# Two-layer trunk: FFNs, gated linear attention, differential attention and convolution

A Trainium2 kernel in raw Bass, and a series of changes to it. Each change is traced through the code, then its result is given.

Each pass of `Fori(0, DEPTH)` runs one layer on 256 tokens: a feed-forward block, a mixing block of gated linear attention, differential attention and a 31-tap convolution, a second feed-forward block, and a gated per-layer embedding product. SP streams 93 weight units per layer through a ring of three `raw` buffers, ScalarE copies each into `whi`, VectorE writes the remainder into `wlo`, and TensorE multiplies from both. Activations are transposed through PSUM and split into high and low parts in the same way. Semaphores, most of them wrapped in `Signal`, order the engines: `raw_ready`, `hi_ready`, `lo_ready` and `w_used` carry each weight unit around the ring, `tp_full`, `tp_hi` and `tp_lo` carry each transposed block that is split in two, and `x_half` counts updates of the residual `X`. `Signal` counts grow by a fixed amount per layer, so their waits in the layer loop are a layer multiple plus a position.

## The inputs

The reference program's inputs, by name, type and shape:

~~~text
x: float32 [1, 256, 1024]
p: float32 [2, 1, 256, 256]
ffn1_norm: float32 [2, 1024]
ffn1_w_gate: float32 [2, 1024, 2816]
ffn1_w_up: float32 [2, 1024, 2816]
ffn1_w_down: float32 [2, 2816, 1024]
mix_norm: float32 [2, 1024]
w_in: float32 [2, 1024, 2848]
w_out: float32 [2, 1024, 1024]
gla_gk_up_f: float32 [2, 16, 128]
gla_gk_bias_f: float32 [2, 128]
gla_gk_up_b: float32 [2, 16, 128]
gla_gk_bias_b: float32 [2, 128]
gla_out_norm: float32 [2, 64]
diff_q_norm: float32 [2, 64]
diff_k_norm: float32 [2, 64]
diff_lambda: float32 [2, 4, 64]
diff_out_norm: float32 [2, 128]
rel_bias: float32 [32, 4, 2]
conv_dw_w: float32 [2, 31, 256]
conv_dw_b: float32 [2, 256]
conv_norm_g: float32 [2, 256]
conv_norm_b: float32 [2, 256]
ffn2_norm: float32 [2, 1024]
ffn2_w_gate: float32 [2, 1024, 2816]
ffn2_w_up: float32 [2, 1024, 2816]
ffn2_w_down: float32 [2, 2816, 1024]
ple_norm: float32 [2, 1024]
ple_w_gate: float32 [2, 1024, 1024]
ple_w_proj: float32 [2, 256, 1024]
~~~

## The kernel

This version passes the check below. Parts that the changes do not touch are left out, as marked.

~~~python
from contextlib import ExitStack
import numpy as np
import concourse.bass as bass
from concourse import mybir
P = 128
DEPTH, SEQ, D = 2, 256, 1024
D_FF, D_IN, PLE_DIM = 2816, 2848, 256
TOKS = SEQ // P
KD = D // P
HEADS, DK, DV, CHUNK = 4, 32, 64, 64
DIFF_DQK, DIFF_DV = 64, 128
CONV_K, CONV_PAD = 31, 15
BUCKETS, MAX_DISTANCE = 32, 128
EPS = 1e-6
C_Q, C_K, C_V, C_O, C_LOW, C_DQ, C_DK, C_DV, C_CA, C_CG = 0, 128, 256, 512, 768, 800, 1312, 1824, 2336, 2592
GROUPS = [(C_CA, 512), (C_DQ, 512), (C_DK, 512), (C_DQ // 2, C_DQ // 2), (C_Q, C_DQ // 2), (C_DV, 512)]
S_CW, S_CB, S_CG, S_CBETA = 0, 62, 64, 66
S_GBF, S_GBB, S_GGLA, S_GQ, S_GK, S_GDIFF, S_ONE_LAM, S_LAM, S_LP, S_UP = 68, 69, 70, 71, 72, 73, 74, 75, 76, 332
S_N = 588
K_ID, K_ONE, K_EPS, K_ONE1, K_N = 0, 128, 256, 257, 258
M_BM, M_RST, M_TRI, M_N = 0, 256, 768, 1280
I_HOT, I_REL, I_N = 0, 512, 520
REL_N = 2 * SEQ - 1
WIN = P + SEQ
RING = 3
CHUNKS = D_FF // 256
DOWN = [3, 3, 3, 3, 3, 3, 4]
U_FFN = (0, 52)
U_IN, U_OUT, U_PP, U_PG = 36, 48, 88, 89
UNITS = 93
F_NORM = (0, 15, 22, 37, 41)
F_HT = (4, 26)
F_Y = 19
FILLS = 41
ACT_STEPS = 2
DVE_STEPS = 37
TAPS_AT = [4, 2, 4, 3, 1, 3, 2, 1, 1, 3]
TAPS_PE = (5, 2)
def trunk(nc, x, pt, gains, small, consts, masks, rel, w_gate, w_up, w_down, w_in, w_out, ple_gate, ple_proj, out,
          steps=None):
    f32, f32r, u32 = mybir.dt.float32, mybir.dt.float32r, mybir.dt.uint32
    ALU, ACT, AX = mybir.AluOpType, mybir.ActivationFunctionType, mybir.AxisListType
    act_steps, dve_steps = steps or (ACT_STEPS, DVE_STEPS)
    counted = {}
    scratch = nc.dram_tensor("rel_scratch", (8, P, 512), f32, kind="Internal")
# ... lines 46 to 56 left out
    X = place("X", [P, TOKS, D])
# ... lines 58 to 62 left out
    HT = [place(f"HT{s}", [P, D_FF // P, SEQ], f32r) for s in ("hi", "lo")]
    XS = place("XS", [P, TOKS, 512])
    ACC = XS
    SQ = place("SQ", [P, TOKS, 512])
    h_at = at[0]
    H = place("H", [P, 3, TOKS, 256])
    SG = place("SG", [P, TOKS, 256])
    GB = place("GB", [P, D])
    PT = place("PT", [P, 2, SEQ])
    PTS = [place(f"PT{s}", [P, 2, SEQ], f32r) for s in ("hi", "lo")]
    SM = place("SM", [P, S_N])
    CN = place("CN", [P, K_N])
    CM = place("CM", [P, M_N])
    wb_at = at[0]
    WB = place("WB", [P, 8, WIN])
    U = place("U", [P, 2, SEQ + 2 * CONV_PAD])
    STAT = place("STAT", [P, 128])
    assert at[0] <= 229344, at[0]
    PJ = place("PJ", [P, TOKS, D_IN], offset=ht_at)
    g_at = ht_at + 4 * TOKS * D_IN
    QK = place("QK", [P, 2, SEQ], offset=g_at)
    B = place("B", [P, 2, SEQ], offset=g_at + 2048)
    GA = place("GA", [P, 2, SEQ], offset=g_at + 2 * 2048)
    EP = place("EP", [P, 2, SEQ], offset=g_at + 3 * 2048)
    EN = place("EN", [P, 2, SEQ], offset=g_at + 4 * 2048)
    KET = place("KET", [P, 4, P], offset=g_at + 5 * 2048)
    LOW = place("LOW", [32, SEQ], offset=g_at + 6 * 2048)
    ST = place("ST", [P, 2, 3, 256], offset=g_at + 6 * 2048 + 1024)
    TG = place("TG", [P, 2, 256], offset=g_at + 6 * 2048 + 1024 + 6144)
    assert g_at + 6 * 2048 + 1024 + 6144 + 2048 <= ht_at + 2 * 4 * (D_FF // P) * SEQ
    VR = place("VR", [P, SEQ], offset=g_at + 4 * 2048)[:]
    AS = [place(f"AS{h}", [P, 512], offset=a0_at + 2048 * h) for h in range(4)]
    YC = place("YC", [P, 2, SEQ], offset=a0_at + 8192)
    DIAG = [place("DIAG0", [P, 2 * TAPS_PE[0], P], offset=g_at), place("DIAG1", [P, 2 * TAPS_PE[1], P], offset=a0_at + 10240)]
    assert TAPS_PE[0] <= 6 and TAPS_PE[1] <= 6 and sum(TAPS_AT) + sum(TAPS_PE) == CONV_K
    QT, KT = (place(n, [P, 4, SEQ], offset=a1_at + 8192 * i) for i, n in enumerate(("QT", "KT")))
    WT = [place(f"WT{i}", [P, 512], offset=a1_at + 8192 * i + 4096) for i in (0, 1)]
    SP = place("SP", [P, 2, 4, SEQ], offset=h_at)
    ON = place("ON", [BUCKETS, I_N], offset=wb_at)
    RT = place("RT", [8, 512], offset=wb_at + 4096)
    ident = CN[:, K_ID:K_ID + P]
    SS = STAT[:, 0:4]
    MS = STAT[:, 4:6]
    RS = STAT[:, 6:8]
    TT = STAT[:, 8:16]
    DC = STAT[:, 16:24]
    QS = STAT[:, 24:40]
    KS = STAT[:, 40:56]
    MX = STAT[:, 56:60]
    NX = STAT[:, 60:64]
    SUMS = STAT[:, 64:80]
    RC = STAT[:, 80:96]
    CF = STAT[:, 96:98]
    NLAM = STAT[:, 98:99]
    LE = STAT[:, 99:101]
    YS = STAT[:, 104:112]
    ZS = STAT[:, 112:120]
    LD = STAT[:, 120:122]
    bank = [nc.alloc_psum_tensor(f"bank{i}", [P, 512], f32) for i in range(8)]
    with ExitStack() as ctx:
        class Signal:
            def __init__(self, name, per_layer, primed=0):
                self.sem = ctx.enter_context(nc.semaphore(name))
                self.per_layer, self.primed = per_layer, primed
            def at(self, layer, n):
                return layer * self.per_layer + (self.primed + n)
        passed = {e: ctx.enter_context(nc.semaphore(f"passed_{e}")) for e in ("sp", "pool", "dve")}
        raw_ready = [Signal(f"raw_ready{i}", 32 * (UNITS // RING)) for i in range(RING)]
        hi_ready = Signal("hi_ready", UNITS)
        lo_ready = Signal("lo_ready", UNITS, RING)
        w_used = Signal("w_used", UNITS, RING)
        x_loaded = ctx.enter_context(nc.semaphore("x_loaded"))
        x_rest_loaded = ctx.enter_context(nc.semaphore("x_rest_loaded"))
        const_loaded = ctx.enter_context(nc.semaphore("const_loaded"))
        once_loaded = ctx.enter_context(nc.semaphore("once_loaded"))
        rel_stored = ctx.enter_context(nc.semaphore("rel_stored"))
        rel_loaded = ctx.enter_context(nc.semaphore("rel_loaded"))
        masks_loaded = ctx.enter_context(nc.semaphore("masks_loaded"))
        rel_psum = ctx.enter_context(nc.semaphore("rel_psum"))
        rt_copied = ctx.enter_context(nc.semaphore("rt_copied"))
        y_stored = ctx.enter_context(nc.semaphore("y_stored"))
# ... lines 144 to 235 left out
        OUT_K = ((0, 1, 6, 7), (2, 3, 4, 5))
# ... lines 237 to 246 left out
        STATES = [((0, 0), (0, 2)), ((1, 2),), ((0, 1), (1, 1)), ((1, 3),)]
        PAIR = [(0, 1), (2, 3), (6, 7)]
        G_PAIR = [PAIR[1], PAIR[0]]
        def xhalf(half):
            return slice(512 * half, 512 * half + 512)
        def n_gu(f, c):
            return f * (CHUNKS + 2 + 8) + c
        N_DOWN = (CHUNKS, 2 * CHUNKS + 10)
        N_IN, N_OUT = CHUNKS + 2, CHUNKS + 8
        N_PG = 2 * CHUNKS + 12
        ENDS = {1: [(N_DOWN[0] + h, U_FFN[0] + 22 + 7 * h + 6) for h in (0, 1)],
# ... lines 258 to 260 left out
        ACC_PAIR = {1: (PAIR[2], PAIR[0]), 2: (PAIR[0], PAIR[1]), 3: (PAIR[2], PAIR[1]), 4: (PAIR[1], PAIR[1])}
        PP_PAIR = (PAIR[0], PAIR[2])
        def product_done(layer, n_first, last_unit, tok):
            if tok == 0:
                return gemm_tok0.sem, gemm_tok0.at(layer, n_first + 1)
            return w_used.sem, w_used.at(layer, last_unit + 1)
        block = ctx.enter_context(nc.Block())
        @block.sync
        def _(sp):
            sp.dma_start(CN[:], consts).then_inc(const_loaded, 16)
            sp.dma_start(X[:, :, xhalf(0)], x[:, :, xhalf(0)]).then_inc(x_loaded, 16)
            layer = 0
            def load(us, i, pieces):
                sp.wait_ge(lo_ready.sem, lo_ready.at(layer, 6 * i + (us + 1 - RING)))
                sp.sem_inc(passed["sp"], 1)
                for dst, src in pieces:
                    sp.dma_start(dst, src).then_inc(raw_ready[us % RING].sem, 16)
            def slot(us, k, n):
                return raw[us % RING][:, 0:k * n].rearrange("p (k n) -> p k n", k=k)
            def chunk(cs, i, u0, row):
                n0 = 768 * i + 256 * cs
                for kh in (0, 1):
                    s = slot(u0 + kh, 4, 512)
                    load(u0 + kh, i, [(s[:, :, 0:256], wg_v[row, :, 4 * kh:4 * kh + 4, bass.ds(n0, 256)]),
                                      (s[:, :, 256:512], wu_v[row, :, 4 * kh:4 * kh + 4, bass.ds(n0, 256)])])
            chunk(0, 0, 0, layer)
            sp.dma_start(X[:, :, xhalf(1)], x[:, :, xhalf(1)]).then_inc(x_rest_loaded, 16)
            with sp.Fori(0, DEPTH) as layer:
                def ffn(f):
                    row, u0 = DEPTH * f + layer, U_FFN[f]
                    if f:
                        chunk(0, 0, u0, row)
# ... lines 293 to 328 left out
            for half in (0, 1):
                for tok in (0, 1):
                    sp.wait_ge(x_half.sem, x_half.at(DEPTH - 1, 12 + 2 * half + tok + 1))
                    sp.dma_start(out[:, tok, xhalf(half)], X[:, tok, xhalf(half)]).then_inc(y_stored, 16)
            sp.wait_ge(y_stored, 64)
        @block.gpsimd
        def _(pool):
            pool.dma_start(ON[:], rel).then_inc(once_loaded, 16)
            pool.dma_start(GB[:], gains[0:1, :].partition_broadcast(P)).then_inc(gain_ready.sem, 16)
            pool.wait_ge(rt_copied, 1)
            pool.wait_ge(hi_ready.sem, 20)
            pool.dma_start(scratch.ap(), RT[:].unsqueeze(1).to_broadcast([8, P, 512])).then_inc(rel_stored, 16)
            pool.wait_ge(rel_stored, 16)
            pool.dma_start(WB[:], bass.AP(scratch, P - 1, [[511, P], [512 * P, 8], [1, WIN]])).then_inc(rel_loaded, 16)
            pool.dma_start(CM[:], masks).then_inc(masks_loaded, 16)
            with pool.Fori(0, DEPTH) as layer:
                pool.wait_ge(x_half.sem, x_half.at(layer, 0))
                pool.dma_start(SM[:], small[layer]).then_inc(small_ready.sem, 16)
                pool.dma_start(PT[:], pt[layer]).then_inc(pt_ready.sem, 16)
                for q in (1, 2, 3, 4):
                    pool.wait_ge(xs_ready.sem, xs_ready.at(layer, 4 * q))
                    pool.dma_start(GB[:], gains[bass.ds(4 * layer + q, 1), :].partition_broadcast(P)).then_inc(gain_ready.sem, 16)
                    if q == 1:
                        pool.wait_ge(w_used.sem, w_used.at(layer, U_OUT))
                        pool.sem_inc(passed["pool"], 1)
                        for h in range(4):
                            nc.gpsimd.memset(AS[h][:], 0.0).then_inc(as_zero.sem, 1)
        @block.scalar
        def _(act):
# ... lines 358 to 363 left out
            def link(ins):
                chain[0] += 1
                ins.then_inc(act_step.sem, 1)
                act.wait_ge(act_step.sem, act_step.at(layer, chain[0]))
            def split(u, i=0):
                act.wait_ge(w_used.sem, w_used.at(layer, 6 * i + (u + 1 - RING)))
                act.wait_ge(raw_ready[u % RING].sem, raw_ready[u % RING].at(layer, 64 * i + 32 * (u // RING + 1)))
                n = unit_words[u]
                nc.scalar.activation(whi[u % RING][:, 0:n], raw[u % RING][:, 0:n], ACT.Copy).then_inc(hi_ready.sem, 1)
            def fill_hi(dst, n, b, gain=1.0):
                act.wait_ge(tp_full.sem, tp_full.at(layer, n + 1))
                src = bank[b][:]
                if len(dst.shape) == 3:
                    src = src.rearrange("p (k t) -> p k t", k=dst.shape[1])
                nc.scalar.activation(dst, src, ACT.Copy, scale=gain).then_inc(tp_hi.sem, 1)
            def norm_fill(q, j, A):
                half, tok = j // 2, j % 2
                fill_hi(A[0][:, 4 * half:4 * half + 4, P * tok:P * tok + P], F_NORM[q] + j, 4 + tok)
            def square(q, half, tok):
                act.wait_ge(x_half.sem, x_half.at(layer, 4 * q - 4 + (2 * half + tok + 1) if q else 0))
                if q:
                    act.wait_ge(rstd_ready.sem, rstd_ready.at(layer, q))
                if 4 * q + 2 * half + tok >= 2:
                    act.wait_ge(sq_done.sem, sq_done.at(layer, 4 * q + 2 * half + tok - 1))
                nc.scalar.activation(SQ[:, tok, :], X[:, tok, xhalf(half)], ACT.Square,
                                     accum_out=SS[:, 2 * tok + half:2 * tok + half + 1]).then_inc(sq_done.sem, 1)
            for tok in (0, 1):
                norm_fill(0, tok, A0)
            split(0)
            split(1)
            with act.Fori(0, DEPTH) as layer:
                def head(q, A, u):
                    norm_fill(q, 2, A)
                    norm_fill(q, 3, A)
                    split(u)
                    if q == 0:
                        act.wait_ge(x_rest_loaded, 16)
                    square(q, 1, 0)
                    square(q, 1, 1)
                def head_sqrt(q):
                    act.wait_ge(ms_ready.sem, ms_ready.at(layer, q + 1))
                    nc.scalar.activation(MS, MS, ACT.Sqrt).then_inc(sd_ready.sem, 1)
                def silu(f, c, i=0):
                    for tok in (0, 1):
                        act.wait_ge(*product_done(layer, 3 * i + n_gu(f, c), 6 * i + U_FFN[f] + 2 * c + 1, tok))
                        act.wait_ge(h_ready.sem, h_ready.at(layer, 6 * i + (2 * (f * CHUNKS + c - 1) + tok + 1)))
                        nc.scalar.activation(SG[:, tok, :], bank[PAIR[c % 3][tok]][:, 0:256], ACT.Silu,
                                             scale=RS[:, tok:tok + 1]).then_inc(silu_ready.sem, 1)
                def ht_fill(f, c, i=0):
                    fill_hi(HT[0][:, bass.ds(6 * i + 2 * c, 2), :], 3 * i + (F_HT[f] + c), 4)
                def ffn(f, next_A):
                    q, u0 = 2 * f, U_FFN[f]
                    def chunk(cs, i):
                        split(u0 + 2 * cs + 2, i)
                        silu(f, cs - 1, i)
                        split(u0 + 2 * cs + 3, i)
                        ht_fill(f, cs - 1, i)
# ... lines 421 to 458 left out
                def sqrt_qk(i):
                    act.wait_ge(dqk_ms.sem, dqk_ms.at(layer, i + 1))
                    S_ = (QS, KS)[i]
# ... lines 462 to 467 left out
                def softmax(h):
                    act.wait_ge(sc_biased.sem, sc_biased.at(layer, h + 1))
                    for j in range(4):
                        ins = nc.scalar.activation(SP[:, h % 2, j, :], SP[:, h % 2, j, :], ACT.Exp, bias=NX[:, j:j + 1],
                                                   accum_out=SUMS[:, 4 * h + j:4 * h + j + 1])
                    ins.then_inc(p_ready.sem, 1)
                def wT_copy(h):
                    act.wait_ge(wT_psum.sem, wT_psum.at(layer, h + 1))
                    if h >= 2:
                        act.wait_ge(o_psum.sem, o_psum.at(layer, h - 1))
                    nc.scalar.activation(WT[h % 2][:], bank[5][:], ACT.Copy).then_inc(wT_ready.sem, 1)
# ... lines 479 to 546 left out
                act.wait_ge(ket_T.sem, ket_T.at(layer, 1))
                nc.scalar.activation(KET[:].rearrange("p a b -> p (a b)"), bank[4][:], ACT.Copy).then_inc(ket_ready.sem, 1)
                diagonals(0)
                softmax(2)
                wT_copy(1)
                diagonals(1)
                softmax(3)
                split(49)
                split(50)
                for t in (0, 1):
                    act.wait_ge(gla_o.sem, gla_o.at(layer, t + 1))
                    nc.scalar.activation(SQ[:, 1, 256 * t:256 * t + 256], bank[2 + t][:, 0:256], ACT.Square).then_inc(gla_sq.sem, 1)
                    if t == 0:
                        act.wait_ge(ln_centred.sem, ln_centred.at(layer, 1))
                        nc.scalar.activation(SQ[:, 0, :], ACC[:, 0, :], ACT.Square).then_inc(ln_sq.sem, 1)
                act.wait_ge(ln_var.sem, ln_var.at(layer, 1))
                nc.scalar.activation(VR, bank[4][:, SEQ:2 * SEQ], ACT.Sqrt, bias=eps).then_inc(ln_sd.sem, 1)
                act.wait_ge(gla_ms.sem, gla_ms.at(layer, 1))
                nc.scalar.activation(YS, YS, ACT.Sqrt).then_inc(gla_sd.sem, 1)
                wT_copy(2)
                fill_hi(A1[0][:, 0:2, :], F_Y, 4, SM[:, S_GGLA:S_GGLA + 1])
                wT_copy(3)
                act.wait_ge(ln_y.sem, ln_y.at(layer, 1))
                for ct in (0, 1):
                    ins = nc.scalar.activation(YC[:, ct, :], ACC[:, 0, SEQ * ct:SEQ * ct + SEQ], ACT.Identity,
                                               scale=SM[:, S_CG + ct:S_CG + ct + 1],
                                               bias=SM[:, S_CBETA + ct:S_CBETA + ct + 1])
                link(ins)
                yc = YC[:].rearrange("p a b -> p (a b)")
                nc.scalar.activation(ACC[:, 0, :], yc, ACT.Tanh, scale=0.5).then_inc(conv_tanh.sem, 1)
                act.wait_ge(o_scaled.sem, o_scaled.at(layer, 1))
                for t in (0, 1):
                    ins = nc.scalar.activation(SQ[:, t, :], PJ[:, t, C_DQ:C_DQ + 512], ACT.Square)
                ins.then_inc(o_sq.sem, 1)
                act.wait_ge(conv_act.sem, conv_act.at(layer, 1))
                nc.scalar.activation(A1[0][:, 6:8, :].rearrange("p a b -> p (a b)"), yc, ACT.Copy).then_inc(conv_hi.sem, 1)
                act.wait_ge(o_ms.sem, o_ms.at(layer, 1))
                nc.scalar.activation(ZS, ZS, ACT.Sqrt).then_inc(o_sd.sem, 1)
                fill_hi(A1[0][:, 2:4, :], F_Y + 1, 5, SM[:, S_GDIFF:S_GDIFF + 1])
                fill_hi(A1[0][:, 4:6, :], F_Y + 2, 6, SM[:, S_GDIFF:S_GDIFF + 1])
# ... lines 587 to 594 left out
                act.wait_ge(pt_ready.sem, pt_ready.at(layer, 16))
                act.wait_ge(w_used.sem, w_used.at(layer, U_FFN[1] + 22 + 12))
                nc.scalar.activation(PTS[0][:], PT[:], ACT.Copy).then_inc(pt_hi.sem, 1)
                head(3, A1, 90)
                split(91)
                head_sqrt(3)
                for half in (0, 1):
                    for tok in (0, 1):
                        act.wait_ge(*product_done(layer, N_PG + half, U_PG + 2 * half + 1, tok))
                        if half == 0 and tok == 0:
                            act.wait_ge(rstd_ready.sem, rstd_ready.at(layer, 4))
                        nc.scalar.activation(SQ[:, tok, :], bank[ACC_PAIR[4][half][tok]][:], ACT.Tanh,
                                             scale=RS[:, tok:tok + 1]).then_inc(pg_tanh.sem, 1)
                    if half == 0:
                        split(92)
                        act.wait_ge(x_half.sem, x_half.at(layer, 14))
                        split(UNITS)
                        for tok in (0, 1):
                            norm_fill(4, tok, A0)
                        split(UNITS + 1)
                counted["act"] = chain[0]
        @block.vector
        def _(dve):
            nc.vector.memset(U[:], 0.0)
            dve.wait_ge(x_loaded, 16)
            nc.vector.memset(STAT[:, 122:123], 0.0).then_inc(x_half.sem, 1)
            nc.vector.memset(STAT[:, 123:124], 0.0).then_inc(xs_ready.sem, 1)
            nc.vector.memset(STAT[:, 124:125], 0.0).then_inc(tp_lo.sem, 1)
            nc.vector.memset(STAT[:, 125:126], 0.0).then_inc(lo_ready.sem, RING)
            nc.vector.memset(STAT[:, 126:127], 0.0).then_inc(h_ready.sem, 6)
            layer = 0
            chain = [0]
# ... lines 627 to 630 left out
            def split(u, i=0):
                dve.wait_ge(hi_ready.sem, hi_ready.at(layer, 6 * i + (u + 1)))
                n = unit_words[u]
                nc.vector.tensor_tensor(wlo[u % RING][:, 0:n], raw[u % RING][:, 0:n],
                                        whi[u % RING][:, 0:n].bitcast(f32), ALU.subtract).then_inc(lo_ready.sem, 1)
            def fill_lo(hi, lo, n, b, gain=None):
                dve.wait_ge(tp_hi.sem, tp_hi.at(layer, n + 1))
                src = bank[b][:]
                if len(lo.shape) == 3:
                    src = src.rearrange("p (k t) -> p k t", k=lo.shape[1])
                if gain is None:
                    ins = nc.vector.tensor_tensor(lo, src, hi.bitcast(f32), ALU.subtract)
                else:
                    ins = nc.vector.scalar_tensor_tensor(lo, src, gain, hi.bitcast(f32), ALU.mult, ALU.subtract)
                ins.then_inc(tp_lo.sem, 1)
            def norm_fill(q, j, A):
                half, tok = j // 2, j % 2
                v = [a[:, 4 * half:4 * half + 4, P * tok:P * tok + P] for a in A]
                fill_lo(v[0], v[1], F_NORM[q] + j, 4 + tok)
            def update(q, half, tok):
                first, last_unit = ENDS[q][half]
                dve.wait_ge(*product_done(layer, first, last_unit, tok))
                xv = X[:, tok, xhalf(half)]
                nc.vector.scalar_tensor_tensor(xv, bank[ACC_PAIR[q][half][tok]][:], 1.0 if q == 2 else 0.5, xv,
                                               ALU.mult, ALU.add).then_inc(x_half.sem, 1)
            def scaled(q, half, tok):
                if half == 0 and tok == 0:
                    dve.wait_ge(gain_ready.sem, gain_ready.at(layer, 16 * q))
                dve.wait_ge(x_half.sem, x_half.at(layer, 4 * q - 4 + 2 * half + tok + 1 if q else 0))
                if half:
                    dve.wait_ge(tp_full.sem, tp_full.at(layer, F_NORM[q] + tok + 1))
                nc.vector.tensor_tensor(XS[:, tok, :], X[:, tok, xhalf(half)], GB[:, xhalf(half)],
                                        ALU.mult).then_inc(xs_ready.sem, 1)
            scaled(0, 0, 0)
            scaled(0, 0, 1)
            norm_fill(0, 0, A0)
            norm_fill(0, 1, A0)
            split(0)
            split(1)
            with dve.Fori(0, DEPTH) as layer:
                def head(q, A, u):
                    if q == 0:
                        dve.wait_ge(x_rest_loaded, 16)
                    for tok in (0, 1):
                        if q:
                            update(q, 1, tok)
                        scaled(q, 1, tok)
                    if q == 2:
                        split(53)
                    for tok in (0, 1):
                        norm_fill(q, 2 + tok, A)
                    split(u)
                    dve.wait_ge(sq_done.sem, sq_done.at(layer, 4 * q + 4))
                    ss = SS.rearrange("p (t h) -> p t h", t=2)
                    link(nc.vector.tensor_tensor(MS, ss[:, :, 0], ss[:, :, 1], ALU.add))
                    nc.vector.tensor_scalar(MS, MS, 1 / D, EPS, ALU.mult, ALU.add).then_inc(ms_ready.sem, 1)
                def head_rstd(q):
                    dve.wait_ge(sd_ready.sem, sd_ready.at(layer, q + 1))
                    if q < 3:
                        nc.vector.reciprocal(RS, MS).then_inc(rstd_ready.sem, 1)
                    else:
                        link(nc.vector.reciprocal(RS, MS))
                        nc.vector.tensor_scalar(RS, RS, 0.5, None, ALU.mult).then_inc(rstd_ready.sem, 1)
# ... lines 694 to 699 left out
                def ht_fill(f, c, i=0):
                    v = [a[:, bass.ds(6 * i + 2 * c, 2), :] for a in HT]
                    fill_lo(v[0], v[1], 3 * i + (F_HT[f] + c), 4)
                def ffn(f, next_A):
                    q, u0 = 2 * f, U_FFN[f]
                    def chunk(cs, i):
                        split(u0 + 2 * cs + 2, i)
                        hidden(f, cs - 1, i)
                        split(u0 + 2 * cs + 3, i)
                        ht_fill(f, cs - 1, i)
# ... lines 710 to 745 left out
                def ms_qk(i):
                    dve.wait_ge(dqk_sq.sem, dqk_sq.at(layer, i + 1))
                    S_ = (QS, KS)[i]
                    link(nc.vector.tensor_reduce(S_, SQ[:].rearrange("p t (g d) -> p (t g) d", d=DIFF_DQK), AX.X, ALU.add))
                    nc.vector.tensor_scalar(S_, S_, 1 / DIFF_DQK, EPS, ALU.mult, ALU.add).then_inc(dqk_ms.sem, 1)
                def norm_qk(i, c0):
                    dve.wait_ge(dqk_sd.sem, dqk_sd.at(layer, i + 1))
                    S_ = (QS, KS)[i]
# ... lines 754 to 773 left out
                def masked(h):
                    dve.wait_ge(gla_sc.sem, gla_sc.at(layer, h + 1))
                    dve.wait_ge(as_zero.sem, as_zero.at(layer, h + 1))
                    dve.sem_inc(passed["dve"], 1)
                    nc.vector.copy_predicated(AS[h][:], CM[:, M_TRI:M_TRI + 512].bitcast(u32),
                                              bank[(2, 3, 0, 1)[h]][:]).then_inc(gla_a.sem, 1)
# ... lines 780 to 806 left out
                def b2(b):
                    return bank[b][:].rearrange("p (a e) -> p a e", a=2)
# ... lines 809 to 872 left out
                biased(2)
                conv(TAPS_AT[8])
                for h in range(4):
                    masked(h)
                biased(3)
                combine(2)
                st = ST[:].rearrange("p d s e -> p (d s) e")
                for i, b in enumerate((2, 3, 0, 1)):
                    dve.wait_ge(ds_psum.sem, ds_psum.at(layer, i + 1))
                    slots = [3 * d + n - d for d, n in STATES[i]]
                    if len(slots) == 2:
                        ins = nc.vector.tensor_tensor(st[:, slots[0]:slots[1] + 1:slots[1] - slots[0], :], b2(b), bm2, ALU.mult)
                    else:
                        ins = nc.vector.tensor_tensor(st[:, slots[0], :], bank[b][:, 0:256], bm, ALU.mult)
                    ins.then_inc(ds_read.sem, 1)
                dve.wait_ge(ds_read.sem, ds_read.at(layer, 4))
                for dst, src, n in ((1, 0, 1), (2, 1, 2)):
                    nc.vector.scalar_tensor_tensor(ST[:, 0, dst, :], ST[:, 0, src, :], DC[:, n:n + 1], ST[:, 0, dst, :],
                                                   ALU.mult, ALU.add)
                    nb = 3 - n
                    ins = nc.vector.scalar_tensor_tensor(ST[:, 1, 2 - dst, :], ST[:, 1, 2 - src, :],
# ... lines 894 to 899 left out
                dve.wait_ge(conv_pe.sem, conv_pe.at(layer, 1))
                dve.wait_ge(conv_step.sem, conv_step.at(layer, 2 * sum(TAPS_AT)))
                nc.vector.tensor_tensor(ACC[:, 0, :], ACC[:, 0, :], bank[4][:], ALU.add).then_inc(conv_step.sem, 1)
                dve.wait_ge(ln_mean.sem, ln_mean.at(layer, 1))
                a2 = ACC[:, 0, :].rearrange("p (c t) -> p c t", c=2)
                nc.vector.tensor_tensor(a2, a2, bank[4][:, 0:SEQ].unsqueeze(1).to_broadcast([P, 2, SEQ]),
                                        ALU.subtract).then_inc(ln_centred.sem, 1)
                split(49)
                dve.wait_ge(gla_sq.sem, gla_sq.at(layer, 2))
# ... lines 909 to 917 left out
                for t in (0, 1):
                    v = PJ[:, t, 0:256].rearrange("p (h e) -> p h e", h=4)
                    ins = nc.vector.tensor_tensor(v, v, YS[:, 4 * t:4 * t + 4].unsqueeze(2).to_broadcast([P, 4, DV]), ALU.mult)
                ins.then_inc(gla_y.sem, 1)
                dve.wait_ge(ln_sd.sem, ln_sd.at(layer, 1))
                nc.vector.reciprocal(VR, VR).then_inc(ln_rstd.sem, 1)
                dve.wait_ge(ln_rstd.sem, ln_rstd.at(layer, 1))
                nc.vector.tensor_tensor(a2, a2, VR.unsqueeze(1).to_broadcast([P, 2, SEQ]),
                                        ALU.mult).then_inc(ln_y.sem, 1)
                gg = [A1[s][:, 0:2, :] for s in (0, 1)]
                fill_lo(gg[0], gg[1], F_Y, 4, SM[:, S_GGLA:S_GGLA + 1])
                dve.wait_ge(o_psum.sem, o_psum.at(layer, 4))
                rc = RC.rearrange("p (h m t) -> p h m t", h=4, m=2)
                for t in (0, 1):
                    v = PJ[:, t, C_DQ:C_DQ + 512].rearrange("p (h e) -> p h e", h=4)
                    ins = nc.vector.tensor_tensor(v, bank[6 + t][:].rearrange("p (h e) -> p h e", h=4),
                                                  rc[:, :, 0, t:t + 1].to_broadcast([P, 4, DIFF_DV]), ALU.mult)
# ... lines 935 to 944 left out
                lo6 = A1[1][:, 6:8, :].rearrange("p a b -> p (a b)")
                nc.vector.tensor_tensor(lo6, yc, hi6.bitcast(f32), ALU.subtract).then_inc(conv_lo.sem, 1)
                dve.wait_ge(o_sd.sem, o_sd.at(layer, 1))
                link(nc.vector.reciprocal(ZS, ZS))
# ... lines 949 to 966 left out
                dve.wait_ge(pt_hi.sem, pt_hi.at(layer, 1))
                nc.vector.tensor_tensor(PTS[1][:], PT[:], PTS[0][:].bitcast(f32), ALU.subtract).then_inc(pt_lo.sem, 1)
                head(3, A1, 90)
                split(91)
                head_rstd(3)
                for half in (0, 1):
                    for tok in (0, 1):
                        dve.wait_ge(pg_tanh.sem, pg_tanh.at(layer, 2 * half + tok + 1))
                        if half == 0 and tok == 0:
                            dve.wait_ge(w_used.sem, w_used.at(layer, U_PP + 1))
                        nc.vector.scalar_tensor_tensor(SQ[:, tok, :], SQ[:, tok, :], 1.0, bank[PP_PAIR[half][tok]][:],
                                                       ALU.add, ALU.mult).then_inc(pg_mul.sem, 1)
                        dve.wait_ge(pg_mul.sem, pg_mul.at(layer, 2 * half + tok + 1))
                        xv = X[:, tok, xhalf(half)]
                        nc.vector.scalar_tensor_tensor(xv, SQ[:, tok, :], 0.5, xv, ALU.mult, ALU.add).then_inc(x_half.sem, 1)
                    if half == 0:
                        split(92)
                        scaled(4, 0, 0)
                        scaled(4, 0, 1)
                        split(UNITS)
                        norm_fill(4, 0, A0)
                        norm_fill(4, 1, A0)
                        split(UNITS + 1)
                counted["dve"] = chain[0]
        @block.tensor
        def _(pe):
            pe.wait_ge(once_loaded, 16)
            nc.tensor.matmul(bank[0][0:8, :], ON[0:BUCKETS, I_REL:I_REL + 8], ON[0:BUCKETS, I_HOT:I_HOT + 512],
                             start=True, stop=True).then_inc(rel_psum, 1)
            pe.wait_ge(const_loaded, 16)
            nc.tensor.matmul(bank[4][:, 0:P], ident, ident, start=True, stop=True).then_inc(w_used.sem, RING)
            layer = 0
            def product(out, a, k, tok, slot, j, n, n_cols, first, last, col=0):
                t = slice(P * tok, P * tok + P)
                c = slice(n * j + col, n * j + col + n_cols)
# ... lines 1002 to 1004 left out
            def unit_tok0(u, a, ks, pair, first, last, n=512, i=0):
                pe.wait_ge(lo_ready.sem, lo_ready.at(layer, 6 * i + (u + 1)))
                for j, k in enumerate(ks):
                    ins = product(bank[pair[0]][:, 0:n], a, k, 0, u % RING, j, n, n,
                                  first and j == 0, last and j == len(ks) - 1)
                if last:
                    ins.then_inc(gemm_tok0.sem, 1)
            def unit_tok1(u, a, ks, pair, first, last, n=512):
                for j, k in enumerate(ks):
                    ins = product(bank[pair[1]][:, 0:n], a, k, 1, u % RING, j, n, n,
                                  first and j == 0, last and j == len(ks) - 1)
                ins.then_inc(w_used.sem, 1)
            def unit(*args):
                unit_tok0(*args)
                unit_tok1(*args)
# ... lines 1020 to 1024 left out
            def norm_fill(q, j):
                tok = j % 2
                pe.wait_ge(xs_ready.sem, xs_ready.at(layer, 4 * q + j + 1))
                fill(F_NORM[q] + j, 4 + tok, [XS[:, tok, P * k:P * k + P] for k in range(4)], 1 if j else 0)
            norm_fill(0, 0)
            norm_fill(0, 1)
            with pe.Fori(0, DEPTH) as layer:
                def ht_fill(f, c, i=0):
                    pe.wait_ge(h_ready.sem, h_ready.at(layer, 6 * i + (2 * (f * CHUNKS + c) + 2)))
                    fill(3 * i + (F_HT[f] + c), 4, [H[:, c % 3, tok, P * ft:P * ft + P] for ft in (0, 1) for tok in (0, 1)], 0)
                def half_head(q):
                    norm_fill(q, 2)
                    norm_fill(q, 3)
                def ffn(f):
# ... lines 1039 to 1057 left out
                    for half in (0, 1):
                        k0 = 0
                        pair = ACC_PAIR[q + 1][half]
                        for d, n in enumerate(DOWN):
                            u = u0 + 22 + 7 * half + d
                            if half == 0:
                                pe.wait_ge(tp_lo.sem, tp_lo.at(layer, F_HT[f] + (k0 + n - 1) // 2 + 1))
                            if d == 0:
                                pe.wait_ge(h_ready.sem, h_ready.at(layer, 2 * (f * CHUNKS + (8, 9 + f)[half]) + 2))
                            unit(u, HT, range(k0, k0 + n), pair, d == 0, d == 6)
                            k0 += n
                            if half == 0 and d == 0:
                                ht_fill(f, CHUNKS - 1)
                            if half == 1 and d == 1:
                                norm_fill(q + 1, 0)
                            if half == 1 and d == 2:
                                norm_fill(q + 1, 1)
                ffn(0)
                def group(g):
                    n = GROUPS[g][1]
                    pair = G_PAIR[g % 2]
                    if g == 0:
                        pe.wait_ge(h_ready.sem, h_ready.at(layer, 2 * CHUNKS))
                        pe.wait_ge(tp_lo.sem, tp_lo.at(layer, F_NORM[1] + 2))
                    if g == 1:
# ... lines 1083 to 1119 left out
                def transpose_w(h):
                    pe.wait_ge(w_ready.sem, w_ready.at(layer, h + 1))
                    if h == 0:
                        pe.wait_ge(z_min.sem, z_min.at(layer, 1))
                    else:
                        pe.wait_ge(wT_ready.sem, wT_ready.at(layer, h))
                    transposes(5, [SP[:, h % 2, t, P * kt:P * kt + P] for kt in (0, 1) for t in (0, 1)], wT_psum)
                def values(h):
                    pe.wait_ge(wT_ready.sem, wT_ready.at(layer, h + 1))
                    for t in (0, 1):
                        for kt in (0, 1):
                            ins = nc.tensor.matmul(bank[6 + t][:, DIFF_DV * h:DIFF_DV * h + DIFF_DV],
                                                   WT[h % 2][:, P * (2 * kt + t):P * (2 * kt + t) + P],
                                                   PJ[:, kt, C_DV + DIFF_DV * h:C_DV + DIFF_DV * h + DIFF_DV],
                                                   start=kt == 0, stop=kt == 1)
                    ins.then_inc(o_psum.sem, 1)
                def conv_taps(i):
                    pe.wait_ge(diag_ready.sem, diag_ready.at(layer, i + 1))
                    for j in range(TAPS_PE[i]):
                        tap = sum(TAPS_AT) + i * TAPS_PE[0] + j
                        for ct in (0, 1):
                            ins = nc.tensor.matmul(bank[4][:, SEQ * ct:SEQ * ct + SEQ], DIAG[i][:, 2 * j + ct, :],
                                                   U[:, ct, tap:tap + SEQ], start=i == 0 and j == 0 and ct == 0,
                                                   stop=i == 1 and j == TAPS_PE[1] - 1, skip_group_check=True)
                    if i == 1:
                        ins.then_inc(conv_pe.sem, 1)
# ... lines 1146 to 1186 left out
                    if h == 2:
                        pe.wait_ge(proj_ready.sem, proj_ready.at(layer, 12))
                    gla_scores(h)
                transpose_w(1)
                diff_scores(3)
                pe.wait_ge(ket_ready.sem, ket_ready.at(layer, 1))
                for i, b in enumerate((2, 3, 0, 1)):
                    pe.wait_ge(gla_a.sem, gla_a.at(layer, i + 1))
                    for j, (d, n) in enumerate(STATES[i]):
                        tok, r = n // 2, slice(CHUNK * (n % 2), CHUNK * (n % 2) + CHUNK)
                        ins = nc.tensor.matmul(bank[b][:, 256 * j:256 * j + 256], KET[r, 2 * d + tok, :],
                                               PJ[r, tok, C_V:C_V + 256], start=True, stop=True)
                    ins.then_inc(ds_psum.sem, 1)
                conv_taps(0)
                conv_taps(1)
                ones = CN[:, K_ONE:K_ONE + P]
                pe.wait_ge(st_ready.sem, st_ready.at(layer, 1))
                for tok in (0, 1):
# ... lines 1205 to 1238 left out
                def gla_part(half):
                    pe.wait_ge(lo_ready.sem, lo_ready.at(layer, U_OUT + half + 1))
                    for tok in (0, 1):
                        for j in (0, 1):
                            product(bank[OUT_PAIR[half][tok]][:], A1, j, tok, (U_OUT + half) % RING, j, 512, 512,
                                    j == 0, False)
                def conv_part(half):
                    for tok in (0, 1):
                        for j in (2, 3):
                            ins = product(bank[OUT_PAIR[half][tok]][:], A1, 4 + j, tok, (U_OUT + half) % RING, j, 512, 512,
                                          False, False)
                    ins.then_inc(w_used.sem, 1)
                OUT_PAIR = ACC_PAIR[2]
                pe.wait_ge(tp_lo.sem, tp_lo.at(layer, F_Y + 1))
                values(3)
                gla_part(0)
                gla_part(1)
                pe.wait_ge(conv_lo.sem, conv_lo.at(layer, 1))
                conv_part(0)
                pe.wait_ge(o_y.sem, o_y.at(layer, 1))
                for i, b in enumerate((5, 6)):
                    fill(F_Y + 1 + i, b, [PJ[:, tok, C_DQ + P * (2 * i + h):C_DQ + P * (2 * i + h) + P]
                                          for h in (0, 1) for tok in (0, 1)], i)
                conv_part(1)
                pe.wait_ge(tp_lo.sem, tp_lo.at(layer, F_Y + 3))
                unit(50, A1, OUT_K[1], OUT_PAIR[0], False, True)
                unit_tok0(51, A1, OUT_K[1], OUT_PAIR[1], False, True)
# ... lines 1266 to 1268 left out
                ffn(1)
                pe.wait_ge(lo_ready.sem, lo_ready.at(layer, U_PP + 1))
                pe.wait_ge(pt_lo.sem, pt_lo.at(layer, 1))
                pe.wait_ge(x_half.sem, x_half.at(layer, 10))
                for half in (0, 1):
                    for tok in (0, 1):
                        for k in (0, 1):
                            ins = product(bank[PP_PAIR[half][tok]][:], PTS, k, tok, U_PP % RING, k, 1024, 512,
                                          k == 0, k == 1, 512 * half)
                            if half == 1 and tok == 1 and k == 1:
                                ins.then_inc(w_used.sem, 1)
                half_head(3)
                pe.wait_ge(tp_lo.sem, tp_lo.at(layer, F_NORM[3] + 2))
                unit(89, A1, range(4), PAIR[1], True, False)
                pe.wait_ge(tp_lo.sem, tp_lo.at(layer, F_NORM[3] + 4))
                unit(90, A1, range(4, 8), PAIR[1], False, True)
                pe.wait_ge(pg_tanh.sem, pg_tanh.at(layer, 1))
                unit_tok0(91, A1, range(4), PAIR[1], True, False)
                pe.wait_ge(pg_tanh.sem, pg_tanh.at(layer, 2))
                unit_tok1(91, A1, range(4), PAIR[1], True, False)
                norm_fill(4, 0)
                norm_fill(4, 1)
                unit(92, A1, range(4, 8), PAIR[1], False, True)
    return counted
def bucket_one_hot():
    rel = np.arange(REL_N) - (SEQ - 1)
# ... lines 1295 to 1301 left out
def kernel(x, p, ffn1_norm, ffn1_w_gate, ffn1_w_up, ffn1_w_down, mix_norm, w_in, w_out,
# ... lines 1303 to 1310 left out
    A = np.asarray
# ... lines 1312 to 1316 left out
    for col, v in ((S_GGLA, gla_out_norm), (S_GQ, diff_q_norm), (S_GK, diff_k_norm), (S_GDIFF, diff_out_norm)):
        small[:, :, col] = np.tile(A(v), (1, P // A(v).shape[1]))
# ... lines 1319 to 1350 left out
    def build(steps):
        nc = bacc.Bacc("TRN2", target_bir_lowering=False, num_devices=1)
        args = [nc.dram_tensor(n, v.shape, mybir.dt.from_np(v.dtype), kind="ExternalInput").ap() for n, v in inputs.items()]
        args.append(nc.dram_tensor("out", (P, TOKS, D), mybir.dt.float32, kind="ExternalOutput").ap())
# ... lines 1355 to 1362 left out
~~~

## The check

Each version is built for the chip and then run in the instruction-level simulator with its race detector on. The run must end, and the outputs must be finite and agree with the reference within bounds. A version can fail by a data race (a PSUM bank conflict among them), a semaphore race, a deadlock, NaN or inf, wrong values, a read of memory that it has not written, or a refusal by the build. The simulator fills memory that was never written with NaN and refuses most reads of bytes that still belong to an earlier tile.

## Change 1, to the kernel above

~~~diff
--- before.py
+++ after.py
@@ -1282,10 +1282,8 @@
                 unit(89, A1, range(4), PAIR[1], True, False)
                 pe.wait_ge(tp_lo.sem, tp_lo.at(layer, F_NORM[3] + 4))
                 unit(90, A1, range(4, 8), PAIR[1], False, True)
-                pe.wait_ge(pg_tanh.sem, pg_tanh.at(layer, 1))
-                unit_tok0(91, A1, range(4), PAIR[1], True, False)
                 pe.wait_ge(pg_tanh.sem, pg_tanh.at(layer, 2))
-                unit_tok1(91, A1, range(4), PAIR[1], True, False)
+                unit(91, A1, range(4), PAIR[1], True, False)
                 norm_fill(4, 0)
                 norm_fill(4, 1)
                 unit(92, A1, range(4, 8), PAIR[1], False, True)
~~~

The change replaces the separate `pg_tanh` waits before `unit_tok0(91, ...)` and `unit_tok1(91, ...)` with one wait for the second count, followed by `unit(91, ...)`. Two things are to be checked: whether `pg_tanh` can reach its second count before any product of unit 91 is issued, and whether both banks of `PAIR[1]` have been read by the tanh steps before unit 91 overwrites them.

On the scalar engine, half 0's two tanh steps wait for `product_done(layer, N_PG + half, U_PG + 2 * half + 1, tok)`, whose last unit is 90. Token 0 waits for the `gemm_tok0` increment of `unit(90, ...)`, and token 1 for `w_used` at count 91 of the layer, which that unit's `unit_tok1` supplies. Token 0 also waits for `rstd_ready` at 4, from `head_rstd(3)`, which stands before the vector engine's first `pg_tanh` wait. Both steps precede the scalar engine's `split(92)`. `pg_tanh` therefore reaches 2 with unit 90 as the last product it needs.

`ACC_PAIR[4]` is `(PAIR[1], PAIR[1])`, so the token 0 step reads bank 2 and the token 1 step bank 3, and each adds one on completion. The wait for 2 now stands before `unit(91, ...)`, so both reads are over before either bank is restarted. The vector engine's step reads the `PP_PAIR` banks 0, 1, 6 and 7. `unit` calls `unit_tok0` and then `unit_tok1`, so unit 91 still adds one to `w_used`.

Verdict: it passes the check.

Result: the version passed the check.

## Change 2, to the kernel above

~~~diff
--- before.py
+++ after.py
@@ -34,7 +34,7 @@
 FILLS = 41
 ACT_STEPS = 2
 DVE_STEPS = 37
-TAPS_AT = [4, 2, 4, 3, 1, 3, 2, 1, 1, 3]
+TAPS_AT = [5, 2, 4, 3, 1, 3, 2, 1, 1, 2]
 TAPS_PE = (5, 2)
 def trunk(nc, x, pt, gains, small, consts, masks, rel, w_gate, w_up, w_down, w_in, w_out, ple_gate, ple_proj, out,
           steps=None):
@@ -132,6 +132,7 @@
         lo_ready = Signal("lo_ready", UNITS, RING)
         w_used = Signal("w_used", UNITS, RING)
         x_loaded = ctx.enter_context(nc.semaphore("x_loaded"))
+        gain_rest_loaded = ctx.enter_context(nc.semaphore("gain_rest_loaded"))
         x_rest_loaded = ctx.enter_context(nc.semaphore("x_rest_loaded"))
         const_loaded = ctx.enter_context(nc.semaphore("const_loaded"))
         once_loaded = ctx.enter_context(nc.semaphore("once_loaded"))
@@ -334,7 +335,9 @@
         @block.gpsimd
         def _(pool):
             pool.dma_start(ON[:], rel).then_inc(once_loaded, 16)
-            pool.dma_start(GB[:], gains[0:1, :].partition_broadcast(P)).then_inc(gain_ready.sem, 16)
+            pool.dma_start(GB[:, xhalf(0)], gains[0:1, xhalf(0)].partition_broadcast(P)).then_inc(gain_ready.sem, 16)
+            pool.wait_ge(raw_ready[0].sem, 32)
+            pool.dma_start(GB[:, xhalf(1)], gains[0:1, xhalf(1)].partition_broadcast(P)).then_inc(gain_rest_loaded, 16)
             pool.wait_ge(rt_copied, 1)
             pool.wait_ge(hi_ready.sem, 20)
             pool.dma_start(scratch.ap(), RT[:].unsqueeze(1).to_broadcast([8, P, 512])).then_inc(rel_stored, 16)
@@ -553,6 +556,7 @@
                 softmax(3)
                 split(49)
                 split(50)
+                nc.scalar.activation(STAT[:, 101:102], eps, ACT.Sqrt)
                 for t in (0, 1):
                     act.wait_ge(gla_o.sem, gla_o.at(layer, t + 1))
                     nc.scalar.activation(SQ[:, 1, 256 * t:256 * t + 256], bank[2 + t][:, 0:256], ACT.Square).then_inc(gla_sq.sem, 1)
@@ -563,6 +567,7 @@
                 nc.scalar.activation(VR, bank[4][:, SEQ:2 * SEQ], ACT.Sqrt, bias=eps).then_inc(ln_sd.sem, 1)
                 act.wait_ge(gla_ms.sem, gla_ms.at(layer, 1))
                 nc.scalar.activation(YS, YS, ACT.Sqrt).then_inc(gla_sd.sem, 1)
+                nc.scalar.activation(STAT[:, 102:103], eps, ACT.Tanh)
                 wT_copy(2)
                 fill_hi(A1[0][:, 0:2, :], F_Y, 4, SM[:, S_GGLA:S_GGLA + 1])
                 wT_copy(3)
@@ -671,6 +676,7 @@
                 def head(q, A, u):
                     if q == 0:
                         dve.wait_ge(x_rest_loaded, 16)
+                        dve.wait_ge(gain_rest_loaded, 16)
                     for tok in (0, 1):
                         if q:
                             update(q, 1, tok)
@@ -921,11 +927,11 @@
                 ins.then_inc(gla_y.sem, 1)
                 dve.wait_ge(ln_sd.sem, ln_sd.at(layer, 1))
                 nc.vector.reciprocal(VR, VR).then_inc(ln_rstd.sem, 1)
+                gg = [A1[s][:, 0:2, :] for s in (0, 1)]
+                fill_lo(gg[0], gg[1], F_Y, 4, SM[:, S_GGLA:S_GGLA + 1])
                 dve.wait_ge(ln_rstd.sem, ln_rstd.at(layer, 1))
                 nc.vector.tensor_tensor(a2, a2, VR.unsqueeze(1).to_broadcast([P, 2, SEQ]),
                                         ALU.mult).then_inc(ln_y.sem, 1)
-                gg = [A1[s][:, 0:2, :] for s in (0, 1)]
-                fill_lo(gg[0], gg[1], F_Y, 4, SM[:, S_GGLA:S_GGLA + 1])
                 dve.wait_ge(o_psum.sem, o_psum.at(layer, 4))
                 rc = RC.rearrange("p (h m t) -> p h m t", h=4, m=2)
                 for t in (0, 1):
@@ -1064,10 +1070,11 @@
                                 pe.wait_ge(tp_lo.sem, tp_lo.at(layer, F_HT[f] + (k0 + n - 1) // 2 + 1))
                             if d == 0:
                                 pe.wait_ge(h_ready.sem, h_ready.at(layer, 2 * (f * CHUNKS + (8, 9 + f)[half]) + 2))
-                            unit(u, HT, range(k0, k0 + n), pair, d == 0, d == 6)
+                            unit_tok0(u, HT, range(k0, k0 + n), pair, d == 0, d == 6)
+                            if half == 0 and d == 1:
+                                ht_fill(f, CHUNKS - 1)
+                            unit_tok1(u, HT, range(k0, k0 + n), pair, d == 0, d == 6)
                             k0 += n
-                            if half == 0 and d == 0:
-                                ht_fill(f, CHUNKS - 1)
                             if half == 1 and d == 1:
                                 norm_fill(q + 1, 0)
                             if half == 1 and d == 2:
@@ -1249,8 +1256,8 @@
                                           False, False)
                     ins.then_inc(w_used.sem, 1)
                 OUT_PAIR = ACC_PAIR[2]
+                values(3)
                 pe.wait_ge(tp_lo.sem, tp_lo.at(layer, F_Y + 1))
-                values(3)
                 gla_part(0)
                 gla_part(1)
                 pe.wait_ge(conv_lo.sem, conv_lo.at(layer, 1))
~~~

The change splits the first `GB` load in two, shifts a convolution tap, adds two small activations into `STAT`, and reorders `fill_lo`, `ht_fill` and `values(3)`. Two things are to be checked: whether each half of `GB` has landed before `scaled` reads it, and whether `ht_fill(f, CHUNKS - 1)` between `unit_tok0` and `unit_tok1` leaves every `w_used` and `tp_lo` wait reachable.

Of `GB`, `scaled(0, 0, tok)` reads only `GB[:, xhalf(0)]`, whose load gives `gain_ready` its first 16. The other columns are read in `head(0, ...)`, after `dve.wait_ge(gain_rest_loaded, 16)`, the full increment of their load. Pool issues that load once `raw_ready[0]` holds 32, unit 0's two pieces. The next load of `GB` waits for `xs_ready` at 4, behind all four scaled steps. In the second layer both halves come from the q = 4 load, counted by `gain_ready`.

Over `DOWN`, half 0 waits for `tp_lo` at `F_HT[f]` plus 2, 3, 5, 6, 8, 9 and 11. Fill `CHUNKS - 1` is the eleventh, so of these waits only d = 6 needs it, and it is issued in d = 1. It needs chunk 10, the products of units u0+20 and u0+21. Unit u0+23 still adds one to `w_used`, which is first needed by `split` of u0+26. The kernel above issues the fill ahead of unit u0+23 and passes, so the fill's `h_ready` wait does not depend on that increment.

`values(3)` needs `wT_copy(3)`, and the moved `fill_lo` needs a `fill_hi` standing before the scalar engine's `ln_y` wait. `TAPS_AT` still sums to 24; `STAT` columns 101 and 102 lie between `LE` and `YS`.

Verdict: it passes the check.

Result: the version passed the check.

## Change 3, on top of change 1

~~~diff
--- before.py
+++ after.py
@@ -606,7 +606,6 @@
                         nc.scalar.activation(SQ[:, tok, :], bank[ACC_PAIR[4][half][tok]][:], ACT.Tanh,
                                              scale=RS[:, tok:tok + 1]).then_inc(pg_tanh.sem, 1)
                     if half == 0:
-                        split(92)
                         act.wait_ge(x_half.sem, x_half.at(layer, 14))
                         split(UNITS)
                         for tok in (0, 1):
@@ -970,6 +969,8 @@
                 split(91)
                 head_rstd(3)
                 for half in (0, 1):
+                    if half == 0:
+                        split(92)
                     for tok in (0, 1):
                         dve.wait_ge(pg_tanh.sem, pg_tanh.at(layer, 2 * half + tok + 1))
                         if half == 0 and tok == 0:
@@ -980,7 +981,6 @@
                         xv = X[:, tok, xhalf(half)]
                         nc.vector.scalar_tensor_tensor(xv, SQ[:, tok, :], 0.5, xv, ALU.mult, ALU.add).then_inc(x_half.sem, 1)
                     if half == 0:
-                        split(92)
                         scaled(4, 0, 0)
                         scaled(4, 0, 1)
                         split(UNITS)
~~~

The change removes the scalar engine's `split(92)` after half 0's tanh steps and moves the vector engine's `split(92)` to the start of half 0. Two things are to be checked: whether `whi` and `wlo` hold unit 92 when `unit(92, ...)` reads them, and whether `hi_ready` reaches the count that the vector engine's `split(92)` waits for.

Unit 92 lives in slot 2 of the ring. The scalar engine's line now goes from `split(91)` through `head_sqrt(3)` and half 0's tanh steps to `act.wait_ge(x_half.sem, x_half.at(layer, 14))` and then `split(UNITS)`. No copy of unit 92 into `whi[2]` remains, so that buffer keeps unit 89. The tensor engine does not reach `unit(92, ...)`: `norm_fill(4, 0)` stands in front and needs `xs_ready` from `scaled(4, 0, 0)`.

The vector engine's moved `split(92)` waits for `hi_ready` at 93, and units 0 to 91 give 92. The next increment would come from the scalar engine's `split(UNITS)`, behind its wait for 14 `x_half` updates of the layer. Twelve come from `update` for q = 1, 2 and 3. The thirteenth and fourteenth are half 0's two updates of `xv`, which the vector engine issues after its `split(92)`.

So VectorE waits for ScalarE's ninety-third copy, and ScalarE waits for VectorE's two updates. With `lo_ready` one short of 96, SP parks behind them, Pool waits for the `x_half` count that opens the next layer, and the kernel deadlocks.

Verdict: it deadlocks.

Result: the version deadlocked.

~~~text
DeadlockException: Deadlock detected!
simulate(): machine quiescent with 6 timeline(s) still parked — deadlock:
  Core 0: DVE waits for ACT, ACT waits for DVE.
  The program has branches, so an instruction said to be still to come may never run.
  Core 0: DVE is stuck at I-3513 (TensorTensor, kernel.py:633): hi_ready (Sem106) is 92 and must be >= 93. ACT I-1188 (Activation, kernel.py:372) adds 1 on each pass of its loop, and ACT is stuck in that loop at I-2236; 67 more instructions would add to it.
  Core 0: ACT is stuck at I-2236 (EventSemaphore, just before kernel.py:372): x_half (Sem122) is 13 and must be >= 15. DVE I-2536 (TensorScalarPtr, kernel.py:653) adds 1 on each pass of its loop, and DVE is stuck in that loop at I-3513; 15 more instructions would add to it.
[cut]
~~~

## Change 4, on top of change 2

~~~diff
--- before.py
+++ after.py
@@ -127,7 +127,9 @@
             def at(self, layer, n):
                 return layer * self.per_layer + (self.primed + n)
         passed = {e: ctx.enter_context(nc.semaphore(f"passed_{e}")) for e in ("sp", "pool", "dve")}
-        raw_ready = [Signal(f"raw_ready{i}", 32 * (UNITS // RING)) for i in range(RING)]
+        raw_ready = [Signal(f"raw_ready{i}", 32 * (UNITS // RING), 0 if i else -16) for i in range(RING)]
+        first_gates = ctx.enter_context(nc.semaphore("first_gates"))
+        first_hi = ctx.enter_context(nc.semaphore("first_hi"))
         hi_ready = Signal("hi_ready", UNITS)
         lo_ready = Signal("lo_ready", UNITS, RING)
         w_used = Signal("w_used", UNITS, RING)
@@ -284,7 +286,11 @@
                     s = slot(u0 + kh, 4, 512)
                     load(u0 + kh, i, [(s[:, :, 0:256], wg_v[row, :, 4 * kh:4 * kh + 4, bass.ds(n0, 256)]),
                                       (s[:, :, 256:512], wu_v[row, :, 4 * kh:4 * kh + 4, bass.ds(n0, 256)])])
-            chunk(0, 0, 0, layer)
+            s = slot(0, 4, 512)
+            sp.dma_start(s[:, :, 0:256], wg_v[0, :, 0:4, 0:256]).then_inc(first_gates, 16)
+            sp.dma_start(s[:, :, 256:512], wu_v[0, :, 0:4, 0:256]).then_inc(raw_ready[0].sem, 16)
+            s = slot(1, 4, 512)
+            load(1, 0, [(s[:, :, 0:256], wg_v[0, :, 4:8, 0:256]), (s[:, :, 256:512], wu_v[0, :, 4:8, 0:256])])
             sp.dma_start(X[:, :, xhalf(1)], x[:, :, xhalf(1)]).then_inc(x_rest_loaded, 16)
             with sp.Fori(0, DEPTH) as layer:
                 def ffn(f):
@@ -336,7 +342,7 @@
         def _(pool):
             pool.dma_start(ON[:], rel).then_inc(once_loaded, 16)
             pool.dma_start(GB[:, xhalf(0)], gains[0:1, xhalf(0)].partition_broadcast(P)).then_inc(gain_ready.sem, 16)
-            pool.wait_ge(raw_ready[0].sem, 32)
+            pool.wait_ge(raw_ready[0].sem, raw_ready[0].at(0, 32))
             pool.dma_start(GB[:, xhalf(1)], gains[0:1, xhalf(1)].partition_broadcast(P)).then_inc(gain_rest_loaded, 16)
             pool.wait_ge(rt_copied, 1)
             pool.wait_ge(hi_ready.sem, 20)
@@ -392,7 +398,11 @@
                                      accum_out=SS[:, 2 * tok + half:2 * tok + half + 1]).then_inc(sq_done.sem, 1)
             for tok in (0, 1):
                 norm_fill(0, tok, A0)
-            split(0)
+            act.wait_ge(w_used.sem, w_used.at(layer, 1 - RING))
+            for j, (ready, n, done) in enumerate(((first_gates, 16, first_hi), (raw_ready[0].sem, 16, hi_ready.sem))):
+                act.wait_ge(ready, n)
+                v = [b[0][:].rearrange("p (k n) -> p k n", k=4)[:, :, 256 * j:256 * j + 256] for b in (whi, raw)]
+                nc.scalar.activation(v[0], v[1], ACT.Copy).then_inc(done, 1)
             split(1)
             with act.Fori(0, DEPTH) as layer:
                 def head(q, A, u):
@@ -670,7 +680,11 @@
             scaled(0, 0, 1)
             norm_fill(0, 0, A0)
             norm_fill(0, 1, A0)
-            split(0)
+            for j, ready in enumerate((first_hi, hi_ready.sem)):
+                dve.wait_ge(ready, 1)
+                v = [b[0][:].rearrange("p (k n) -> p k n", k=4)[:, :, 256 * j:256 * j + 256] for b in (wlo, raw, whi)]
+                ins = nc.vector.tensor_tensor(v[0], v[1], v[2].bitcast(f32), ALU.subtract)
+            ins.then_inc(lo_ready.sem, 1)
             split(1)
             with dve.Fori(0, DEPTH) as layer:
                 def head(q, A, u):
~~~

The change loads and splits unit 0 in gate and up halves, with `first_gates` and `first_hi` signalling the gate half and `raw_ready[0]` primed at -16. Two things are to be checked: whether every wait on `raw_ready[0]` matches the increments its loads deliver, and whether both halves of unit 0 in `whi` and `wlo` are complete when `lo_ready` lets the tensor engine read them.

`Signal.at` adds `primed`, so every `raw_ready[0]` target falls by 16. Unit 0 now gives that semaphore 16, from its up piece, while its gate piece raises `first_gates`. Pool's `raw_ready[0].at(0, 32)` becomes 16, the scalar engine's explicit wait is 16, and unit 3's target `at(0, 64)` is 48, which is 16 + 32. `split(UNITS)` asks for 1024 - 16 = 1008: 16 from unit 0, 30 × 32 from units 3 to 90, and 32 from unit 93. All match.

The scalar engine copies the gate columns after `first_gates` and raises `first_hi`, then the up columns after `raw_ready[0]` and raises `hi_ready` once. The vector engine waits for each before subtracting that half, and only the second subtraction raises `lo_ready`, from 3 to 4. The Trainium skill, page "PSUM — Partial Sum Buffer", calls the VectorE queue strict FIFO, so the first is done by then. The tensor engine's unit 0 and SP's load of unit 3 both wait for 4, behind both halves of `whi[0]`, `wlo[0]` and the reads of `raw[0]`.

Verdict: it passes the check.

Result: the version passed the check.

## Change 5, on top of change 2

~~~diff
--- before.py
+++ after.py
@@ -1070,11 +1070,10 @@
                                 pe.wait_ge(tp_lo.sem, tp_lo.at(layer, F_HT[f] + (k0 + n - 1) // 2 + 1))
                             if d == 0:
                                 pe.wait_ge(h_ready.sem, h_ready.at(layer, 2 * (f * CHUNKS + (8, 9 + f)[half]) + 2))
-                            unit_tok0(u, HT, range(k0, k0 + n), pair, d == 0, d == 6)
-                            if half == 0 and d == 1:
+                            unit(u, HT, range(k0, k0 + n), pair, d == 0, d == 6)
+                            k0 += n
+                            if half == 0 and d == 0:
                                 ht_fill(f, CHUNKS - 1)
-                            unit_tok1(u, HT, range(k0, k0 + n), pair, d == 0, d == 6)
-                            k0 += n
                             if half == 1 and d == 1:
                                 norm_fill(q + 1, 0)
                             if half == 1 and d == 2:
@@ -1256,8 +1255,8 @@
                                           False, False)
                     ins.then_inc(w_used.sem, 1)
                 OUT_PAIR = ACC_PAIR[2]
+                pe.wait_ge(tp_lo.sem, tp_lo.at(layer, F_Y + 1))
                 values(3)
-                pe.wait_ge(tp_lo.sem, tp_lo.at(layer, F_Y + 1))
                 gla_part(0)
                 gla_part(1)
                 pe.wait_ge(conv_lo.sem, conv_lo.at(layer, 1))
~~~

The change issues `ht_fill(f, CHUNKS - 1)` after the whole first down unit of half 0, and puts the `tp_lo` wait for `F_Y` ahead of `values(3)`. Two things are to be checked: whether `tp_lo` can reach that count without `o_psum` from `values(3)`, and whether that `ht_fill` keeps bank 4 and the `tp_full` order consistent with the scalar and vector engines.

`tp_lo` for `F_Y` comes from `fill_lo(gg[0], gg[1], F_Y, 4, ...)`, which in the version it starts from stands ahead of the vector engine's `o_psum` wait at 4. It needs `tp_hi` from the scalar engine's `fill_hi` of `F_Y`, placed after `wT_copy(2)` and before `wT_copy(3)` and the `ln_y` wait. `wT_copy(2)` asks for `o_psum` at 1, the count from `values(0)`. The fourth count, from `values(3)`, is asked for nowhere on this path, so the wait is met while `values(3)` stands behind it.

The last `ht_fill` writes bank 4, while half 0's down products use `PAIR[2]`, banks 6 and 7. Its number is `F_HT[f] + 10`, 14 or 36, directly below the next norm fill, 15 or 37, so `tp_full` keeps the order the `fill_hi` and `fill_lo` waits use. Unit u0+22 is complete in issue order before it, and `split` of u0+25 needs no later unit. Half 0 first asks for this fill at d = 6, with `F_HT[f] + 11`; d = 1 asks for only `F_HT[f] + 3`. No wait loses its source.

Verdict: it passes the check.

Result: the version passed the check.
